# A change to a kernel

A Trainium2 kernel in Tile. Each change is traced through the code before it is run; then its result is given, and at the end why.

## The inputs

From the reference program:

~~~python
D_MODEL = 1024
BATCH = 1
SEQ = 512
DEPTH = 1
EPS = 1e-6
D_FF = 2816
FFN_RES_WEIGHT = 0.5
CONV_DIM = D_MODEL
CONV_K = 3
GLA_HEADS = 4
GLA_DK = D_MODEL // 2 // GLA_HEADS
GLA_DV = D_MODEL // GLA_HEADS
GLA_QK = GLA_HEADS * GLA_DK
GLA_V = GLA_HEADS * GLA_DV
GATE_RANK = 16
GATE_TAU = 16.0
CHUNK = 64
IN_SIZES = (CONV_DIM, CONV_DIM, CONV_DIM, GLA_QK, GLA_QK, GLA_V, GATE_RANK, GLA_V, D_MODEL, D_MODEL)
IN_COLS = sum(IN_SIZES)
SPLIT_POINTS = tuple(int(s) for s in np.cumsum(IN_SIZES)[:-1])
GRID_W = 64
NA_HEADS = 8
NA_HEAD_DIM = 64
NA_WIDTH = NA_HEADS * NA_HEAD_DIM
NA_ROWS = 8
NA_COLS = 16
RET_HEADS = 4
RET_QK_DIM = 64
RET_V_DIM = 2 * RET_QK_DIM
RET_QK_WIDTH = RET_HEADS * RET_QK_DIM
RET_V_WIDTH = RET_HEADS * RET_V_DIM
RET_CHUNK = 128
ROPE_BASE = 10000.0
MIX_WIDTH = NA_WIDTH + RET_V_WIDTH
IN_WIDTH = 3 * NA_WIDTH + 2 * RET_QK_WIDTH + 2 * RET_V_WIDTH
D_FF_2 = 4 * D_MODEL
NEG = -1e30
F32 = jnp.float32
_drawn_inputs = setup_inputs
def setup_inputs(seed=0):
    out = dict(first_inputs(seed))
    for name, value in second_inputs(seed + 1).items():
        if name != "x":
            out[name + "_2"] = value
    return out
def setup_inputs(seed=0):
    import zlib
    import numpy as np
    out = dict(_drawn_inputs(seed))
    spreads = {}
    factors = {'norm_ffn1_g': 3.689,
     'gate_b': 3.791,
     'gla_norm_g': 8.0,
     'norm_ffn2_g': 6.05,
     'na_rpb_2': 127.178,
     'ret_norm_gain_2': 18.836,
     'norm_mix_2': 3.119,
     'norm_mlp_2': 9.711,
     'norm_final_2': 19.085}
    for name, (base, spread) in spreads.items():
        noise = np.random.default_rng([zlib.crc32(name.encode()), seed]).standard_normal(out[name].shape)
        drawn = base * np.exp(spread * noise) if base else spread * noise
        out[name] = __import__('jax').numpy.asarray(drawn.astype(out[name].dtype))
    for name, factor in factors.items():
        out[name] = (out[name] * factor).astype(out[name].dtype)
    return out
~~~

## The kernel

This version passes the check below. Parts that the changes do not touch are left out, as marked.

~~~python
from collections import deque
from contextlib import ExitStack
import numpy as np
import concourse.bass as bass
import concourse.tile as tile
from concourse import mybir
from concourse._compat import with_exitstack
F32 = mybir.dt.float32
F32R = mybir.dt.float32r
I32 = mybir.dt.int32
AF = mybir.ActivationFunctionType
ALU = mybir.AluOpType
AX = mybir.AxisListType
P = 128
S = 512
D = 1024
KD = 8
DFF = 2816
KF = 22
DFF2 = 4096
# ... lines 21 to 26 stand in the diff
C_GB, C_RG, C_DEC, C_N = 88, 92, 96, 104
class Group:
    def __init__(self, w, kt, ops, evac, tok=False, pre=None):
        self.w, self.kt, self.ops, self.evac = w, kt, ops, evac
# ... lines 31 to 36 stand in the diff
        nc = self.nc = tc.nc
        self.const = ctx.enter_context(tc.tile_pool(name="const", bufs=1))
        self.big = ctx.enter_context(tc.tile_pool(name="big", bufs=1))
        self.small = ctx.enter_context(tc.tile_pool(name="small", bufs=4))
        self.wp = ctx.enter_context(tc.tile_pool(name="wp", bufs=3))
        self.ps = ctx.enter_context(tc.tile_pool(name="ps", bufs=5, space=bass.MemoryType.PSUM))
        self.pm = ctx.enter_context(tc.tile_pool(name="pm", bufs=2, space=bass.MemoryType.PSUM))
        self.po = ctx.enter_context(tc.tile_pool(name="po", bufs=1, space=bass.MemoryType.PSUM))
        self.free_slots = deque(range(NSLOT))
# ... lines 46 to 52 stand in the diff
        a = self.big.tile(list(shape), dt, tag=f"s{s}", name=f"s{s}")
        self.slot_of[id(a)] = (s, a)
        return a
    def drop(self, *tiles):
        for a in tiles:
            s, _ = self.slot_of.pop(id(a))
            self.free_slots.append(s)
    def sm(self, n, tag, dt=F32):
        return self.small.tile([P, n], dt, tag=tag, name=tag)
    def acc(self):
        return self.ps.tile([P, S], F32, tag="acc", name="acc")
    def ma(self):
# ... lines 65 to 80 stand in the diff
        raw = self.wp.tile([P, 1024], F32, tag="raw", name="raw")
        self.nc.sync.dma_start(
            out=raw[:, :nk * wide].rearrange("p (k n) -> p k n", k=nk), in_=g.w[:, k0:k0 + nk, :]
        )
        return raw
    def split_w(self, c, raw):
        g, k0, nk = c
        n = nk * (512 if g.tok else P * len(g.ops))
        hi = self.wp.tile([P, 1024], F32R, tag="hi", name="hi")
        lo = self.wp.tile([P, 1024], F32R, tag="lo", name="lo")
# ... lines 91 to 93 left out
    def run(self):
# ... lines 95 to 97 left out
        for i, (g, k0, nk) in enumerate(chunks):
# ... lines 99 to 109 left out
            for kk in range(nk):
                k = k0 + kk
                st, sp = k == 0, k == g.kt - 1
# ... lines 113 to 121 left out
                else:
                    for m, op in enumerate(g.ops):
                        xh, xl = op[k]
                        o = (kk * len(g.ops) + m) * P
                        wh, wl = hi[:, o:o + P], lo[:, o:o + P]
# ... lines 127 to 134 stand in the diff
            self.pump()
    def col(self, name, m):
        c = GAIN[name] + m
        return self.cst[:, c:c + 1]
    def split(self, src, scale=None):
        nc = self.nc
        hi, lo = self.t(F32R), self.t(F32R)
# ... lines 142 to 148 left out
    def square_sum(self, total, src, scale=1.0):
# ... lines 150 to 154 left out
        sq = self.t()
        nc.scalar.activation(sq, src, AF.Square, scale=scale)
# ... lines 157 to 165 left out
        for _ in range(3):
# ... lines 167 to 169 left out
    def col_sums(self, ps, c0, total):
        for b in range(4):
            a = total[:, b * P:b * P + P]
            self.nc.tensor.matmul(ps[:, c0 + b:c0 + b + 1], lhsT=a, rhs=self.ones[:, 0:1], start=True, stop=True)
    def row(self, y):
        nc = self.nc
        dg = self.t()
        nc.vector.tensor_tensor(
            dg.rearrange("p (b j) -> p b j", b=4),
            self.ident.unsqueeze(1).to_broadcast([P, 4, P]),
            y.unsqueeze(2).to_broadcast([P, 4, P]), ALU.mult,
        )
        return dg
    def spread(self, dg):
        nc = self.nc
        ps = self.ma()
        nc.tensor.matmul(ps, lhsT=self.ones, rhs=dg, start=True, stop=True)
        self.drop(dg)
        r = self.t()
# ... lines 189 to 195 stand in the diff
        m = self.sm(4, "nm")
        y = self.sm(4, "ny")
        self.nc.vector.tensor_scalar(m, ps[:, 0:4], 1.0 / D, EPS, ALU.mult, ALU.add)
        if mode == "twice":
# ... lines 200 to 204 left out
        if mode == "twice":
# ... lines 206 to 210 left out
            v.tensor_scalar(m3, m2[:, 4:8], 1.0, EPS, ALU.mult, ALU.add)
            self.rsqrt(z, m3)
            s = self.sm(4, "ns")
            v.tensor_tensor(s, z, y, ALU.mult)
# ... lines 215 to 227 stand in the diff
    def gate_up(j):
        def evac(ps):
            c.finish(box["gen"])
            r = box["R"]
# ... lines 232 to 244 left out
        def evac(ps):
            for i in range(2):
                m = 2 * g + i
                nc.vector.scalar_tensor_tensor(x[m], ps[i], 0.5, x[m], ALU.mult, ALU.add)
                if g == 3 and i == 0:
                    for j in range(KF):
                        c.drop(*h[j])
                after(m)
# ... lines 253 to 257 left out
class Next:
    def __init__(self, c, x, gain, mode="plain"):
        self.c, self.x, self.gain, self.mode = c, x, gain, mode
        self.xs, self.box, self.tot = {}, {}, [None, None]
    def __call__(self, m):
        c = self.c
        if self.gain is not None:
            g = c.gfm[:, m:m + 1] if self.mode == "twice" else c.col(self.gain, m)
            self.xs[m] = c.split(self.x[m], g)
        self.tot[0] = c.square_sum(self.tot[0], self.x[m])
# ... lines 268 to 276 stand in the diff
    q, k, v, on, cs, os_, m1, ms, cf = {}, {}, {}, {}, {}, {}, {}, {}, {}
    gl = {}
    B64 = lambda a: a.rearrange("p (n c) -> p n c", c=64)
    wide = lambda a: a.unsqueeze(2).to_broadcast([P, 8, 64])
    def qk(g):
        def evac(ps):
            c.finish(box["gen"])
            for i in range(2):
                dst, j, scale = (q, 2 * g + i, P ** -0.5) if g < 2 else (k, 2 * g - 4 + i, 1.0)
                dst[j] = c.t()
                nc.vector.scalar_tensor_tensor(dst[j], ps[i], scale, box["R"], ALU.mult, ALU.mult)
        return evac
    def glr(ps):
        gl["lr"] = c.t()
        nc.vector.tensor_tensor(gl["lr"], ps[0], box["R"], ALU.mult)
    def values(g):
        def evac(ps):
            for b in range(4):
# ... lines 295 to 302 stand in the diff
        one = c.ones[:, 0:1]
# ... lines 304 to 310 stand in the diff
            gb = c.cst[:, C_GB + h:C_GB + h + 1]
            a_.activation(e, ps, AF.Abs, bias=gb)
# ... lines 313 to 338 stand in the diff
            st[h, 0] = None
            o[h] = (c.t(), c.t())
        def part_a(h, pr):
            qr, kr, ks, qi, dec = prep[h]
# ... lines 343 to 348 left out
            kt = c.t(shape=(P, P))
            a_.activation(kt, ps[:, P:2 * P], AF.Copy)
            live[h, pr] = (sc, kt)
        def part_b(h, pr):
            sc, kt = live[h, pr]
            dec = prep[h][4]
# ... lines 355 to 371 left out
        def part_c(h, pr):
# ... lines 373 to 387 left out
            for d in range(2):
                a_.activation(o[h][d][:, pr * P:pr * P + P], ps[:, P * d:P * d + P], AF.Copy)
            for ch in (2 * pr, 2 * pr + 1):
                s = st.pop((h, ch))
                if s is not None:
# ... lines 393 to 446 stand in the diff
            a, y = c.t(), c.t()
            nc.vector.tensor_tensor(a, ps[0], r, ALU.mult)
            nc.vector.tensor_tensor(a, ps[1], a, ALU.mult)
# ... lines 450 to 457 left out
    def conv_out(g):
        def evac(ps):
            for i in range(2):
                m = 2 * g + i
                nc.vector.tensor_tensor(cf[m], ps[i], cf[m], ALU.mult)
                cs[m] = c.split(cf[m])
                c.drop(cf[m])
# ... lines 465 to 472 stand in the diff
            nc.vector.tensor_tensor(s, ps[1], s, ALU.mult)
            m1[j] = s
            if j == KD - 1:
                for m in range(KD):
                    c.drop(*cs[m])
# ... lines 478 to 483 stand in the diff
                nc.vector.tensor_tensor(s, ps[i], box["R"], ALU.mult)
                nc.scalar.activation(s, s, AF.Silu)
                nc.gpsimd.tensor_tensor(s, s, on[m], ALU.mult)
                c.drop(on[m])
                os_[m] = c.split(s)
                c.drop(s)
        return evac
    def merge_gla(j):
        def evac(ps):
            s = c.t()
            nc.vector.tensor_tensor(s, ps[0], box["R"], ALU.mult)
# ... lines 495 to 505 left out
        def evac(ps):
            for i in range(2):
                m = 2 * g + i
                nc.vector.tensor_tensor(x[m], ps[i], x[m], ALU.add)
                if m == KD - 1:
                    for j in range(KD):
                        c.drop(*ms[j])
                after(m)
# ... lines 514 to 519 left out
        c.plan.append(Group(w_v[g], KD, [xs], values(g), tok=True))
# ... lines 521 to 524 left out
    for j in range(KD):
        c.plan.append(Group(w[next(it)], KD, [xs, cs], merge_conv(j)))
    for g in range(4):
        c.plan.append(Group(w[next(it)], KD, [xs, xs], gate_o(g)))
    for j in range(KD):
# ... lines 530 to 684 stand in the diff
            sc = 1.0 if kind == "q" else 0.125
            v_.scalar_tensor_tensor(a, ps[0], sc, box["S"], ALU.mult, ALU.mult)
            v_.scalar_tensor_tensor(b, ps[1], sc, box["S"], ALU.mult, ALU.mult)
            p_.tensor_tensor(t, a, cos, ALU.mult)
            p_.tensor_tensor(u, b, sin, ALU.mult)
            v_.tensor_tensor(t, t, u, ALU.subtract)
            p_.tensor_tensor(a, a, sin, ALU.mult)
            p_.tensor_tensor(u, b, cos, ALU.mult)
            v_.tensor_tensor(a, a, u, ALU.add)
# ... lines 694 to 761 stand in the diff
            if j == 3:
                v_.tensor_tensor(sd, ps, lo, ALU.mult)
            elif j:
                v_.tensor_tensor(sd[:, 0:n], ps[:, 0:n], lo[:, 384 - n:384], ALU.mult)
# ... lines 766 to 768 left out
        def part_b(h, j):
            if j == 0:
                outs[h] = c.mc()
            sd = sds.pop((h, j))
            nc.tensor.matmul(outs[h], lhsT=rv[j][:, h * P:h * P + P], rhs=sd, start=j == 0, stop=j == 3)
# ... lines 774 to 820 stand in the diff
                m = 2 * g + i
                v_.tensor_tensor(x[m], ps[i], x[m], ALU.add)
                if m == KD - 1:
                    for j in range(KD):
# ... lines 825 to 839 stand in the diff
    nc = c.nc
    xs, box = src.xs, src.box
    HT = DFF2 // P // 2
    for half in range(2):
        h = {}
        def up(g, h=h, half=half):
            def evac(ps):
# ... lines 847 to 849 left out
                    nc.vector.tensor_tensor(z, ps[i], box["R"], ALU.mult)
# ... lines 851 to 859 left out
            def evac(ps):
                for i in range(2):
                    m = 2 * g + i
                    nc.vector.tensor_tensor(x[m], ps[i], x[m], ALU.add)
                    if g == 3 and i == 0:
                        for j in range(HT):
                            c.drop(*h[j])
                    if half == 1:
                        after(m)
# ... lines 869 to 877 left out
):
# ... lines 879 to 881 left out
    c.cst = c.const.tile([P, C_N], F32, name="cst")
    c.ident = c.const.tile([P, P], F32, name="ident")
    c.ones = c.const.tile([P, P], F32, name="ones")
    c.mask = c.const.tile([P, P], I32, name="mask")
# ... lines 886 to 891 stand in the diff
    x = {}
    for m in range(KD):
        x[m] = c.t()
        nc.sync.dma_start(out=x[m], in_=xt[m])
    nc.scalar.dma_start(out=c.ident, in_=ident)
    nc.scalar.dma_start(out=c.mask, in_=mask)
# ... lines 898 to 903 stand in the diff
        nc.gpsimd.memset(t, 0.0)
    nc.vector.tensor_tensor(c.gfm, c.cst[:, GAIN["gf"]:GAIN["gf"] + 8], c.cst[:, GAIN["gm2"]:GAIN["gm2"] + 8], ALU.mult)
# ... lines 906 to 925 left out
def _pack(w, cols, wide=256, rows=None):
    k = w.shape[0] // P
    g = len(cols) // wide
    return np.ascontiguousarray(w[:, cols].reshape(k, P, g, wide).transpose(2, 1, 0, 3))
def _tiles(*starts):
    return np.concatenate([np.arange(s, s + P) for s in starts])
def _layout(i):
# ... lines 933 to 936 left out
    dec = np.concatenate([f["ret_decay_fwd_2"][0], f["ret_decay_bwd_2"][0]])
# ... lines 938 to 948 left out
    nm = np.zeros((P, 7, 16), np.float32)
# ... lines 950 to 958 left out
    wide = np.zeros((8, 15, 63 + 16), np.float32)
# ... lines 960 to 968 left out
    a["cos"] = np.tile(np.cos(ang).T, (4, 1))
    a["sin"] = np.tile(np.sin(ang).T, (4, 1))
# ... lines 971 to 976 left out
    cb, cc, cu, q, k, v, lr, r, ga, gb = np.cumsum([0, D, D, D, 512, 512, D, 16, D, D]).tolist()
# ... lines 978 to 988 left out
    a["mix_w"] = np.concatenate(parts)
    a["mix_v"] = _pack(w, np.arange(v, v + D), 512)
    lrw = np.zeros((D, P), np.float32)
    lrw[:, :16] = w[:, lr:lr + 16]
# ... lines 993 to 1001 stand in the diff
    return {n: np.ascontiguousarray(v) for n, v in a.items()}
_INS = [
    "xt", "cst", "ident", "mask", "nmask", "gwu", "rpbw", "cos", "sin", "dist", "f1_gu", "f1_dn", "mix_w",
    "mix_v", "mix_glr", "f2_gu", "f2_dn", "at_w", "at_rv", "at_out", "up", "dn",
]
_OUT = ((KD, P, S), "float32")
def kernel(**inputs):
# ... lines 1009 to 1013 left out
    for name in _INS:
        arr = laid[name]
        arrays[f"in_{name}_dram"] = arr
        args.append(nc.dram_tensor(f"in_{name}_dram", arr.shape, mybir.dt.from_np(arr.dtype), kind="ExternalInput").ap())
    args.append(nc.dram_tensor("out_0_dram", _OUT[0], mybir.dt.from_np(np.dtype(_OUT[1])), kind="ExternalOutput").ap())
# ... lines 1019 to 1022 left out
~~~

## The check

Each version is built for the chip and then run in the instruction-level simulator with its race detector on. The run must end, and the outputs must be finite and agree with the reference within bounds. A version can fail by a data race, a semaphore race, a deadlock, NaN or inf, wrong values, a read of memory that it has not written, or a refusal by the build. The simulator fills memory that was never written with NaN and refuses most reads of bytes that still belong to an earlier tile. Tile gives a tile its slot at its first write; tiles of one tag take their slots in the order in which the code first writes them, while other ready work may be reordered; a deadlock over slots is found when the kernel is built. The race detector takes semaphore waits and drains, with what follows from them, as order. Queue order serves between TensorE's matmuls and transposes, except in the row-tile case below; on another engine it does not order a compute instruction's write after an earlier compute instruction's read, whatever the distance. It also counts as data races, when nothing orders them, two engines on one PSUM bank and 32-partition quadrant, reads included; two matmuls from different row tiles of one tiling mode into one bank and quadrant; and two Pool instructions in which different Q7 cores both read or both write the same 16 partitions, the cores being counted from each operand's start partition. A wait on an engine's compute instruction covers its earlier compute instructions. Most reads of SBUF or PSUM bytes last written under another tensor's name are refused, padding included.

## Change 1, to the kernel above

~~~diff
--- before.py
+++ after.py
@@ -21,6 +21,7 @@
 EPS = 1e-6
 MAGIC = float(0x5F3759DF)
 NSLOT = 78
+RET_STEP, NA_FIRST, NA_STEP, NA_HALF = 2, 8, 1.3, 25
 GAIN = {
     n: i * 8 for i, n in enumerate(["g1", "gm", "g3", "gf", "gm2", "gp", "gl", "gn", "cw0", "cw1", "cw2"])
 }
@@ -31,6 +32,14 @@
         self.tok, self.pre = tok, pre
         step = 2 if tok else 4
         self.chunks = [(k, min(step, kt - k)) for k in range(0, kt, step)]
+def timeline(events):
+    events = sorted(events, key=lambda e: e[0])
+    now = 0
+    for at, f in events:
+        while now < at:
+            now += 1
+            yield
+        f()
 class Core:
     def __init__(self, ctx, tc):
         self.tc = tc
@@ -46,7 +55,7 @@
         self.slot_of = {}
         self.low = NSLOT
         self.plan = []
-        self.side = deque()
+        self.side = []
     def t(self, dt=F32, shape=(P, S)):
         s = self.free_slots.popleft()
         self.low = min(self.low, len(self.free_slots))
@@ -65,16 +74,18 @@
         return self.pm.tile([P, S], F32, tag="ma", name="ma")
     def mc(self):
         return self.po.tile([P, S], F32, tag="mc", name="mc")
-    def pump(self, n=1):
-        while n and self.side:
+    def pump(self):
+        for gen in list(self.side):
             try:
-                next(self.side[0])
-                n -= 1
+                next(gen)
             except StopIteration:
-                self.side.popleft()
+                self.side.remove(gen)
+    def spawn(self, gen):
+        self.side.append(gen)
+        return gen
     def finish(self, gen):
         while gen in self.side:
-            self.pump(1)
+            self.pump()
     def load(self, c):
         g, k0, nk = c
         wide = 512 if g.tok else P * len(g.ops)
@@ -127,8 +138,7 @@
                         nc.tensor.matmul(g.acc[m], lhsT=wh, rhs=xh, start=st, stop=False)
                         nc.tensor.matmul(g.acc[m], lhsT=wh, rhs=xl, start=False, stop=False)
                         nc.tensor.matmul(g.acc[m], lhsT=wl, rhs=xh, start=False, stop=sp)
-                    if kk % 2 == 1 or k == g.kt - 1:
-                        self.pump()
+                    self.pump()
             if k0 + nk == g.kt:
                 g.evac(g.acc)
         while self.side:
@@ -189,7 +199,8 @@
         nc.scalar.activation(r, ps, AF.Copy)
         return r
     def norm(self, box, totals, mode="plain"):
-        yield
+        for _ in range(4):
+            yield
         ps = self.ma()
         for n, a in enumerate(totals):
             self.col_sums(ps, 4 * n, a)
@@ -215,13 +226,32 @@
             box["s"] = s
         dg = self.row(y)
         dg2 = self.row(s) if mode == "twice" else None
-        yield
+        for _ in range(3):
+            yield
         box["R"] = self.spread(dg)
         if dg2 is not None:
             box["S"] = self.spread(dg2)
-def next_input(c, src, m, gain, xs, tot):
-    xs[m] = c.split(src, c.col(gain, m))
-    tot[0] = c.square_sum(tot[0], src)
+def log_decay(c):
+    v_, a_ = c.nc.vector, c.nc.scalar
+    z = c.cst[:, C_DEC:C_DEC + 8]
+    y, w2, t, u = (c.sm(8, f"lg{i}") for i in range(4))
+    a_.activation(y, z, AF.Exp)
+    v_.tensor_scalar(t, y, -1.0, 2.0, ALU.mult, ALU.add)
+    v_.reciprocal(t, t)
+    v_.tensor_tensor(t, t, y, ALU.mult)
+    v_.tensor_tensor(w2, t, t, ALU.mult)
+    v_.tensor_scalar(u, w2, 1.0 / 19, 1.0 / 17, ALU.mult, ALU.add)
+    for n in (15, 13, 11, 9, 7, 5, 3, 1):
+        v_.tensor_tensor(u, u, w2, ALU.mult)
+        v_.tensor_scalar(u, u, 1.0 / n, None, ALU.add)
+    v_.tensor_tensor(u, u, t, ALU.mult)
+    v_.tensor_scalar(c.lg, u, -2.0, None, ALU.mult)
+    v_.tensor_scalar(t, y, -1.0, 1.0, ALU.mult, ALU.add)
+    a_.activation(w2, t, AF.Ln)
+    near = c.sm(8, "lgi", I32)
+    v_.tensor_scalar(near, y, 0.5, None, ALU.is_gt)
+    v_.copy_predicated(c.lg, near, w2)
+    v_.tensor_scalar(c.nlg, c.lg, -1.0, None, ALU.mult)
 def plan_swiglu(c, w_gu, w_down, x, xs, box, gain, after):
     nc = c.nc
     h = {}
@@ -268,9 +298,7 @@
         if self.mode == "twice":
             self.tot[1] = c.square_sum(self.tot[1], self.x[m], c.col("gf", m))
         if m == KD - 1:
-            gen = c.norm(self.box, [a for a in self.tot if a is not None], self.mode)
-            self.box["gen"] = gen
-            c.side.append(gen)
+            self.box["gen"] = c.spawn(c.norm(self.box, [a for a in self.tot if a is not None], self.mode))
 def plan_mixer(c, w, w_v, w_glr, x, src, gwu, after):
     nc = c.nc
     xs, box = src.xs, src.box
@@ -295,8 +323,7 @@
                 v[b, g] = c.t()
                 nc.scalar.activation(v[b, g], ps[b], AF.Copy, scale=box["y"][:, b:b + 1])
             if g == 1:
-                gl["gen"] = gla()
-                c.side.append(gl["gen"])
+                gl["gen"] = c.spawn(gla())
         return evac
     def gla():
         v_, a_, p_ = nc.vector, nc.scalar, nc.gpsimd
@@ -304,7 +331,7 @@
         units = [(h, pr) for h in range(4) for pr in range(4)]
         st, live, prep, o = {}, {}, {}, {}
         ysum = c.sm(16, "gm")
-        def prepare(h):
+        def prep1(h):
             ps = c.ma()
             nc.tensor.matmul(ps, lhsT=gwu[:, h * P:h * P + P], rhs=gl["lr"][0:16, :], start=True, stop=True)
             z, e = c.t(), c.t()
@@ -313,26 +340,28 @@
             v_.tensor_scalar(z, ps, gb, 0.0, ALU.add, ALU.min)
             a_.activation(e, e, AF.Exp, scale=-1.0)
             a_.activation(e, e, AF.Ln, bias=one)
-            yield
-            v_.tensor_tensor(z, z, e, ALU.subtract)
-            b = e
+            prep[h] = (z, e)
+        def prep2(h):
+            z, b = prep[h]
+            v_.tensor_tensor(z, z, b, ALU.subtract)
             v_.tensor_tensor_scan(b, c.reset, z, 0.0, ALU.mult, ALU.add)
             b3 = B64(b)
             ref, last = b3[:, :, 31], b3[:, :, 63]
             er, dec = c.sm(8, "er"), c.sm(8, "dec")
+            v_.tensor_tensor(B64(z), b3, wide(ref), ALU.subtract)
+            ep, em = c.t(), c.t()
             a_.activation(er, ref, AF.Exp, scale=1.0 / 16)
             a_.activation(dec, last, AF.Exp, scale=1.0 / 16)
-            ep, em = c.t(), c.t()
-            v_.tensor_tensor(B64(z), b3, wide(ref), ALU.subtract)
             a_.activation(ep, z, AF.Exp, scale=1.0 / 16)
             a_.activation(em, z, AF.Exp, scale=-1.0 / 16)
-            yield
             v_.tensor_tensor(B64(z), wide(last), b3, ALU.subtract)
             a_.activation(z, z, AF.Exp, scale=1.0 / 16)
+            prep[h] = (ep, em, z, b, er, dec)
+        def prep3(h):
+            ep, em, z, qi, er, dec = prep[h]
             p_.tensor_tensor(ep, ep, q[h], ALU.mult)
             v_.tensor_tensor(em, em, k[h], ALU.mult)
             v_.tensor_tensor(z, z, k[h], ALU.mult)
-            qi = b
             v_.tensor_tensor(B64(qi), B64(ep), wide(er), ALU.mult)
             c.drop(q[h], k[h])
             prep[h] = (ep, em, z, qi, dec)
@@ -393,54 +422,51 @@
                     c.drop(s)
             if pr == 3:
                 c.drop(*prep[h][:4])
-                tot = c.square_sum(None, o[h][0])
-                tot = c.square_sum(tot, o[h][1])
-                yield
-                yield
-                pt = c.ma()
-                c.col_sums(pt, 0, tot)
-                c.drop(tot)
-                v_.tensor_scalar(ysum[:, 4 * h:4 * h + 4], pt[:, 0:4], 1.0 / 256, EPS, ALU.mult, ALU.add)
-        nc.scalar.preload_act_table_set("natural_log_exp_and_others")
-        pend = deque()
-        for h in range(5):
-            if h < 4:
-                for _ in prepare(h):
-                    yield
-                    if pend:
-                        for f in pend.popleft():
-                            yield from f()
-                yield
-            if h < 4:
-                for pr in range(4):
-                    part_a(h, pr)
-                    yield
-                    part_b(h, pr)
-                    yield
-                    pend.append([lambda h=h, pr=pr: part_c(h, pr)])
-                    if len(pend) > 1 or pr == 3:
-                        for f in pend.popleft():
-                            yield from f()
-        while pend:
-            for f in pend.popleft():
-                yield
-                yield from f()
-        for b in range(4):
-            for g in range(2):
-                c.drop(v[b, g])
-        c.drop(gl["lr"])
-        yield
-        y = c.sm(16, "gy")
-        c.rsqrt(y, ysum)
-        for h in range(4):
-            dg = c.row(y[:, 4 * h:4 * h + 4])
-            yield
-            r = c.spread(dg)
+        def head_sum(h):
+            tot = c.square_sum(None, o[h][0])
+            live[h] = c.square_sum(tot, o[h][1])
+        def head_mean(h):
+            pt = c.ma()
+            tot = live.pop(h)
+            c.col_sums(pt, 0, tot)
+            c.drop(tot)
+            v_.tensor_scalar(ysum[:, 4 * h:4 * h + 4], pt[:, 0:4], 1.0 / 256, EPS, ALU.mult, ALU.add)
+        def head_roots():
+            live["y"] = c.sm(16, "gy")
+            c.rsqrt(live["y"], ysum)
+            for b in range(4):
+                for g in range(2):
+                    c.drop(v[b, g])
+            c.drop(gl["lr"])
+        def head_row(h):
+            live[h] = c.row(live["y"][:, 4 * h:4 * h + 4])
+        def head_scale(h):
+            r = c.spread(live.pop(h))
             for d in range(2):
                 t = o[h][d]
                 v_.scalar_tensor_tensor(t, t, c.col("gl", 2 * h + d), r, ALU.mult, ALU.mult)
                 on[2 * h + d] = t
             c.drop(r)
+        nc.scalar.preload_act_table_set("natural_log_exp_and_others")
+        ev = []
+        step = 4
+        for h in range(4):
+            t0 = 14 + 4 * step * h
+            ev += [(t0 - 13, lambda h=h: prep1(h)), (t0 - 9, lambda h=h: prep2(h)), (t0 - 5, lambda h=h: prep3(h))]
+            for pr in range(4):
+                t = t0 + step * pr
+                ev += [
+                    (t, lambda h=h, pr=pr: part_a(h, pr)),
+                    (t + 3, lambda h=h, pr=pr: part_b(h, pr)),
+                    (t + 6, lambda h=h, pr=pr: part_c(h, pr)),
+                ]
+            t = t0 + 4 * step + 4
+            ev += [(t, lambda h=h: head_sum(h)), (t + 5, lambda h=h: head_mean(h))]
+        t += 7
+        ev += [(t, head_roots), (t + 1, c.log_decay)]
+        for h in range(4):
+            ev += [(t + 2 + 2 * h, lambda h=h: head_row(h)), (t + 5 + 2 * h, lambda h=h: head_scale(h))]
+        return timeline(ev)
     def conv(m):
         def evac(ps):
             r = box["R"]
@@ -465,8 +491,6 @@
         return evac
     def merge_conv(j):
         def evac(ps):
-            if j == 0:
-                c.finish(gl["gen"])
             s = c.t()
             nc.vector.tensor_tensor(s, ps[0], box["R"], ALU.mult)
             nc.scalar.activation(s, s, AF.Sigmoid)
@@ -478,6 +502,7 @@
         return evac
     def gate_o(g):
         def evac(ps):
+            c.finish(gl["gen"])
             for i in range(2):
                 m = 2 * g + i
                 s = c.t()
@@ -530,155 +555,54 @@
         c.plan.append(Group(w[next(it)], KD, [xs, os_], merge_gla(j)))
     for g in range(4):
         c.plan.append(Group(w[next(it)], KD, [ms, ms], proj(g)))
+MIX_ORDER = (4, 5, 0, 1, 6, 7, 2, 3)
 def plan_attention(c, w, w_rv, w_out, x, src, rpbw, dram, after):
     nc = c.nc
     xs, box = src.xs, src.box
     v_, a_, p_ = nc.vector, nc.scalar, nc.gpsimd
-    nq, nk, nv, nvt, rr, rv, rg, ms = {}, {}, {}, {}, {}, {}, {}, {}
-    st = {}
+    nq, nk, nv, nvt, rr, rv, ms = {}, {}, {}, {}, {}, {}, {}
+    st, dw, o = {}, {}, {}
+    at = {m: i for i, m in enumerate(MIX_ORDER)}
     perm_n = lambda a: a.rearrange("p (r b c) -> p r b c", b=4, c=16)
     perm_p = lambda a: a.rearrange("p (b r c) -> p r b c", b=4, c=16)
     BLOCKS = [(0, 2), (0, 3), (1, 3), (2, 2)]
     def new_x(m):
         v_.scalar_tensor_tensor(x[m], x[m], c.col("gf", m), box["R"], ALU.mult, ALU.mult)
-    def qk(g):
+        if m == KD - 1:
+            c.drop(box["R"])
+    def distances():
+        d = {}
+        lg = c.lg
+        def load():
+            d[0], d[1] = c.t(), c.t()
+            nc.sync.dma_start(out=d[0], in_=dram["dist"][:, 0:512])
+            nc.sync.dma_start(out=d[1], in_=dram["dist"][:, 384:896])
+            st["cos"], st["sin"] = c.t(), c.t()
+            nc.sync.dma_start(out=st["cos"], in_=dram["cos"])
+            nc.sync.dma_start(out=st["sin"], in_=dram["sin"])
+            nc.scalar.preload_act_table_set("natural_log_exp_and_others")
+        def terms(h, i):
+            u, e = c.t(), c.t()
+            a_.activation(u, d[i], AF.Relu, scale=c.nlg[:, h:h + 1])
+            a_.activation(e, d[i], AF.Relu, scale=lg[:, 4 + h:5 + h])
+            p_.tensor_tensor(e, e, u, ALU.add)
+            c.drop(u)
+            dw[h, i] = e
+        def expo(h, i):
+            a_.activation(dw[h, i], dw[h, i], AF.Exp, scale=-1.0)
+            if (h, i) == (3, 1):
+                c.drop(d[0], d[1])
+        ev = [(0, load)]
+        for n in range(8):
+            h, i = divmod(n, 2)
+            ev += [(4 + 3 * n, lambda h=h, i=i: terms(h, i)), (8 + 3 * n, lambda h=h, i=i: expo(h, i))]
+        return timeline(ev)
+    def rotary(kind):
         def evac(ps):
             c.finish(box["gen"])
-            for i in range(2):
-                dst, j = (nq, 2 * g + i) if g < 2 else (nk, 2 * g - 4 + i)
-                dst[j] = c.t()
-                v_.tensor_tensor(perm_p(dst[j]), perm_n(ps[i]), perm_n(box["S"]), ALU.mult)
-                new_x(2 * g + i)
-            if g == 3:
-                c.drop(box["R"])
-        return evac
-    def na_values(g):
-        def evac(ps):
-            for i in range(2):
-                nvt[2 * g + i] = c.t()
-                v_.tensor_tensor(perm_p(nvt[2 * g + i]), perm_n(ps[i]), perm_n(box["S"]), ALU.mult)
-            if g == 1:
-                st["na"] = attend()
-                c.side.append(st["na"])
-        return evac
-    def attend():
-        units = [(h, b) for h in range(8) for b in range(4)]
-        nc.scalar.preload_act_table_set("natural_log_exp_and_others")
-        live, bias = {}, {}
-        out = {}
-        def load_bias(h):
-            t = c.t()
-            b4 = t[:, 0:384].rearrange("p (d q) -> p d q", d=3)
-            for r in range(8):
-                nc.sync.dma_start(
-                    out=b4[16 * r:16 * r + 16], in_=rpbw[:, h, :, (7 - r) * 16:(15 - r) * 16]
-                )
-            bias[h] = t
-        def mask_bias(h):
-            t = bias[h]
-            mid, ends = c.t(), c.t()
-            spans = [(ends[:, 0:256], 0, 128, 2), (mid[:, 0:384], 2, 0, 3), (ends[:, 256:512], 5, 0, 2)]
-            for o, mb, bo, n in spans:
-                p_.tensor_tensor(
-                    o.rearrange("p (k r c) -> p k r c", k=n, c=16),
-                    t[:, bo:bo + n * P].rearrange("p (k r c) -> p k r c", k=n, c=16),
-                    c.nmask[:, mb * 16:(mb + n) * 16].rearrange("p (k c) -> p k c", c=16).unsqueeze(2).to_broadcast([P, n, 8, 16]),
-                    ALU.add,
-                )
-            c.drop(t)
-            bias[h] = (mid, ends)
-        def part_a(h, b):
-            k0, n = BLOCKS[b]
-            w_ = n * P
-            if b == 0:
-                mask_bias(h)
-                if h + 2 < 8:
-                    load_bias(h + 2)
-            mid, ends = bias[h]
-            bm = mid[:, 0:w_] if b in (1, 2) else ends[:, 0:256] if b == 0 else ends[:, 256:512]
-            r = slice(64 * (h % 2), 64 * (h % 2) + 64)
-            ps = c.ma()
-            nc.tensor.matmul(ps[:, 0:w_], lhsT=nq[h // 2][r, b * P:b * P + P], rhs=nk[h // 2][r, k0 * P:k0 * P + w_], start=True, stop=True)
-            e = c.t()
-            mx, sm, rc = c.sm(1, "mx"), c.sm(1, "sm"), c.sm(1, "rc")
-            v_.scalar_tensor_tensor(e[:, 0:w_], ps[:, 0:w_], 0.125, bm, ALU.mult, ALU.add)
-            v_.tensor_reduce(mx, e[:, 0:w_], AX.X, ALU.max, negate=True)
-            a_.activation(e[:, 0:w_], e[:, 0:w_], AF.Exp, bias=mx, accum_out=sm)
-            v_.reciprocal(rc, sm)
-            p_.tensor_scalar(e[:, 0:w_], e[:, 0:w_], rc, 1.0, ALU.mult, ALU.mult)
-            live[h, b] = e
-            if b == 3:
-                c.drop(mid, ends)
-        def part_b(h, b):
-            k0, n = BLOCKS[b]
-            e = live[h, b]
-            ps = c.ma()
-            for i in range(n):
-                nc.tensor.transpose(ps[:, i * P:i * P + P], e[:, i * P:i * P + P], c.ident)
-            a_.activation(e[:, 0:n * P], ps[:, 0:n * P], AF.Copy)
-        def part_c(h, b):
-            k0, n = BLOCKS[b]
-            e = live.pop((h, b))
-            j, r = h // 2, slice(64 * (h % 2), 64 * (h % 2) + 64)
-            if h % 2 == 0 and b == 0:
-                out[j] = c.mc()
-            for i in range(n):
-                nc.tensor.matmul(
-                    out[j][r, b * P:b * P + P], lhsT=nv[k0 + i][:, h * 64:h * 64 + 64], rhs=e[:, i * P:i * P + P],
-                    start=i == 0, stop=i == n - 1,
-                )
-            c.drop(e)
-            if h % 2 == 1 and b == 3:
-                hi, lo = c.t(F32R), c.t(F32R)
-                ps = out.pop(j).rearrange("p (b r c) -> p r b c", b=4, c=16)
-                a_.activation(perm_n(hi), ps, AF.Copy)
-                v_.tensor_tensor(perm_n(lo), ps, perm_n(hi.bitcast(F32)), ALU.subtract)
-                ms[j] = (hi, lo)
-        load_bias(0)
-        load_bias(1)
-        for b in range(4):
-            yield
-            ps = c.ma()
-            for j in range(4):
-                nc.tensor.transpose(ps[:, j * P:j * P + P], nvt[j][:, b * P:b * P + P], c.ident)
-            nv[b] = c.t()
-            a_.activation(nv[b], ps, AF.Copy)
-        for j in range(4):
-            c.drop(nvt[j])
-        yield
-        for i in range(len(units) + 2):
-            if i < len(units):
-                part_a(*units[i])
-            if 0 <= i - 1 < len(units):
-                part_b(*units[i - 1])
-            if i >= 2:
-                part_c(*units[i - 2])
-            yield
-        for b in range(4):
-            c.drop(nq[b], nk[b], nv[b])
-    def decay():
-        lg = c.sm(8, "lg")
-        z = c.cst[:, C_DEC:C_DEC + 8]
-        y, w2, t, u = (c.sm(8, f"lg{i}") for i in range(4))
-        a_.activation(y, z, AF.Exp)
-        v_.tensor_scalar(t, y, -1.0, 2.0, ALU.mult, ALU.add)
-        v_.reciprocal(t, t)
-        v_.tensor_tensor(t, t, y, ALU.mult)
-        v_.tensor_tensor(w2, t, t, ALU.mult)
-        v_.tensor_scalar(u, w2, 1.0 / 19, 1.0 / 17, ALU.mult, ALU.add)
-        for n in (15, 13, 11, 9, 7, 5, 3, 1):
-            v_.tensor_tensor(u, u, w2, ALU.mult)
-            v_.tensor_scalar(u, u, 1.0 / n, None, ALU.add)
-        v_.tensor_tensor(u, u, t, ALU.mult)
-        v_.tensor_scalar(lg, u, -2.0, None, ALU.mult)
-        v_.tensor_scalar(t, y, -1.0, 1.0, ALU.mult, ALU.add)
-        a_.activation(w2, t, AF.Ln)
-        big = c.sm(8, "lgi", I32)
-        v_.tensor_scalar(big, y, 0.5, None, ALU.is_gt)
-        v_.copy_predicated(lg, big, w2)
-        return lg
-    def rotary(kind):
-        def evac(ps):
+            if kind == "q":
+                st["dist"] = c.spawn(distances())
+                c.pump()
             a, b = c.t(), c.t()
             t, u = c.t(), c.t()
             cos, sin = st["cos"], st["sin"]
@@ -694,68 +618,29 @@
             c.drop(b, u)
             dst = [c.t(), c.t()]
             for h in range(4):
-                d, o = dst[h // 2], 64 * (h % 2)
-                nc.sync.dma_start(out=d[o:o + 32, :], in_=t[32 * h:32 * h + 32, :])
-                nc.sync.dma_start(out=d[o + 32:o + 64, :], in_=a[32 * h:32 * h + 32, :])
+                d, r = dst[h // 2], 64 * (h % 2)
+                nc.sync.dma_start(out=d[r:r + 32, :], in_=t[32 * h:32 * h + 32, :])
+                nc.sync.dma_start(out=d[r + 32:r + 64, :], in_=a[32 * h:32 * h + 32, :])
             c.drop(t, a)
             rr[kind] = dst
             if kind == "k":
                 c.drop(cos, sin)
         return evac
-    def load_rotary():
-        st["cos"], st["sin"] = c.t(), c.t()
-        nc.sync.dma_start(out=st["cos"], in_=dram["cos"])
-        nc.sync.dma_start(out=st["sin"], in_=dram["sin"])
     def ret_values(ps):
         for b in range(4):
             rv[b] = c.t()
             a_.activation(rv[b], ps[b], AF.Copy, scale=box["s"][:, b:b + 1])
-    def ret_gate(g):
-        def evac(ps):
-            if g == 1:
-                c.finish(st["na"])
-            for i in range(2):
-                s = c.t()
-                v_.tensor_tensor(s, ps[i], box["S"], ALU.mult)
-                rg[2 * g + i] = s
-            if g == 1:
-                for i in range(4):
-                    a_.activation(rg[i], rg[i], AF.Silu)
-                c.drop(box["S"])
-                for m in range(KD):
-                    c.drop(*xs[m])
-                st["ret"] = retain()
-                c.finish(st["na"])
-                for _ in st["ret"]:
-                    pass
-        return evac
+        c.finish(st["dist"])
+        st["ret"] = c.spawn(retain())
     def retain():
-        nc.scalar.preload_act_table_set("natural_log_exp_and_others")
-        lg = decay()
-        d0, d1 = c.t(), c.t()
-        nc.sync.dma_start(out=d0, in_=dram["dist"][:, 0:512])
-        nc.sync.dma_start(out=d1, in_=dram["dist"][:, 384:896])
-        nlg = c.sm(8, "nlg")
-        v_.tensor_scalar(nlg, lg, -1.0, None, ALU.mult)
-        dw, o, cen, sds, outs = {}, {}, {}, {}, {}
-        def weigh(h):
-            dw[h] = []
-            for d in (d0, d1):
-                u, e = c.t(), c.t()
-                v_.tensor_scalar(u, d, 0.0, lg[:, h:h + 1], ALU.max, ALU.mult)
-                v_.tensor_scalar(e, d, 0.0, nlg[:, 4 + h:5 + h], ALU.min, ALU.mult)
-                v_.tensor_tensor(e, e, u, ALU.add)
-                a_.activation(e, e, AF.Exp)
-                c.drop(u)
-                dw[h].append(e)
+        sds, outs, sq = {}, {}, {}
+        sums = c.sm(16, "gm")
         def part_a(h, j):
-            if j == 0 and h + 1 < 4:
-                weigh(h + 1)
             r = slice(64 * (h % 2), 64 * (h % 2) + 64)
             ps = c.ma()
             nc.tensor.matmul(ps, lhsT=rr["k"][h // 2][r, j * P:j * P + P], rhs=rr["q"][h // 2][r, :], start=True, stop=True)
             sd = c.t()
-            lo, hi = dw[h]
+            lo, hi = dw[h, 0], dw[h, 1]
             n = j * P
             if j < 3:
                 v_.tensor_tensor(sd[:, n:], ps[:, n:], hi[:, 0:512 - n], ALU.mult)
@@ -774,47 +659,173 @@
             c.drop(sd)
             if j == 3:
                 o[h] = c.t()
-                a_.activation(o[h], outs[h], AF.Copy)
+                a_.activation(o[h], outs.pop(h), AF.Copy)
         def centre(h):
             ps = c.ma()
-            nc.tensor.matmul(ps, lhsT=c.ones, rhs=o[h], start=True, stop=True)
-            v_.scalar_tensor_tensor(o[h], ps, -1.0 / P, o[h], ALU.mult, ALU.add)
-            cen[h] = c.square_sum(None, o[h])
+            nc.tensor.matmul(ps, lhsT=c.centre, rhs=o[h], start=True, stop=True)
+            a_.activation(o[h], ps, AF.Copy)
+            sq[h] = c.square_sum(None, o[h])
+        def spreads(h):
+            ps = c.ma()
+            c.col_sums(ps, 0, sq[h])
+            c.drop(sq[h])
+            v_.tensor_scalar(sums[:, 4 * h:4 * h + 4], ps[:, 0:4], 1.0 / P, EPS, ALU.mult, ALU.add)
+        def roots():
+            st["y"] = c.sm(16, "gy")
+            c.rsqrt(st["y"], sums)
+            for b in range(4):
+                c.drop(rv[b])
+            c.drop(*rr["q"], *rr["k"])
+        def rows(h):
+            sq[h] = c.row(st["y"][:, 4 * h:4 * h + 4])
         def scale(h):
+            r = c.spread(sq[h])
+            v_.scalar_tensor_tensor(o[h], o[h], c.cst[:, C_RG + h:C_RG + h + 1], r, ALU.mult, ALU.mult)
+            c.drop(r)
+        ev = []
+        for h in range(4):
+            for j in range(4):
+                t = RET_STEP * (4 * h + j)
+                ev += [(t, lambda h=h, j=j: part_a(h, j)), (t + 3, lambda h=h, j=j: part_b(h, j))]
+            ev += [(t + 6, lambda h=h: centre(h)), (t + 11, lambda h=h: spreads(h))]
+        t += 12
+        ev.append((t, roots))
+        for h in range(4):
+            ev += [(t + 2 + 2 * h, lambda h=h: rows(h)), (t + 5 + 2 * h, lambda h=h: scale(h))]
+        return timeline(ev)
+    def ret_gate(g):
+        def evac(ps):
+            if g == 1:
+                c.finish(st["ret"])
+            rg = [c.t(), c.t()]
+            for i in range(2):
+                v_.tensor_tensor(rg[i], ps[i], box["S"], ALU.mult)
+                a_.activation(rg[i], rg[i], AF.Silu)
+            if g == 1:
+                c.drop(box["S"])
+                for m in range(KD):
+                    c.drop(*xs[m])
+            else:
+                st["rg"] = rg
+                return
+            for h, r in enumerate(st["rg"] + rg):
+                p_.tensor_tensor(r, r, o[h], ALU.mult)
+                ms[at[4 + h]] = c.split(r)
+                c.drop(r, o[h])
+            c.finish(st["na"])
+        return evac
+    def heads(kind):
+        def evac(ps):
+            for i, (dst, j) in enumerate(kind):
+                dst[j] = c.t()
+                v_.tensor_tensor(perm_p(dst[j]), perm_n(ps[i]), perm_n(box["S"]), ALU.mult)
+            if (len(nq), len(nvt)) == (1, 2):
+                st["na"] = c.spawn(attend())
+            if new_left:
+                for _ in range(2):
+                    new_x(new_left.pop(0))
+        return evac
+    new_left = list(range(KD))
+    def attend():
+        units = [(h, b) for h in range(8) for b in range(4)]
+        nc.scalar.preload_act_table_set("natural_log_exp_and_others")
+        live, bias = {}, {}
+        out = {}
+        def load_bias(h):
+            t = c.t()
+            b4 = t[:, 0:384].rearrange("p (d q) -> p d q", d=3)
+            for r in range(8):
+                nc.sync.dma_start(
+                    out=b4[16 * r:16 * r + 16], in_=rpbw[:, h, :, (7 - r) * 16:(15 - r) * 16]
+                )
+            bias[h] = t
+        def mask_bias(h):
+            t = bias[h]
+            mid, ends = c.t(), c.t()
+            spans = [(ends[:, 0:256], 0, 128, 2), (mid[:, 0:384], 2, 0, 3), (ends[:, 256:512], 5, 0, 2)]
+            for d, mb, bo, n in spans:
+                p_.tensor_tensor(
+                    d.rearrange("p (k r c) -> p k r c", k=n, c=16),
+                    t[:, bo:bo + n * P].rearrange("p (k r c) -> p k r c", k=n, c=16),
+                    c.nmask[:, mb * 16:(mb + n) * 16].rearrange("p (k c) -> p k c", c=16).unsqueeze(2).to_broadcast([P, n, 8, 16]),
+                    ALU.add,
+                )
+            c.drop(t)
+            bias[h] = (mid, ends)
+        def values(half, b):
             ps = c.ma()
-            c.col_sums(ps, 0, cen[h])
-            c.drop(cen[h])
-            m, y = c.sm(4, "nm"), c.sm(4, "ny")
-            v_.tensor_scalar(m, ps[:, 0:4], 1.0 / P, EPS, ALU.mult, ALU.add)
-            c.rsqrt(y, m)
-            cen[h] = c.row(y)
-            v_.scalar_tensor_tensor(o[h], o[h], c.cst[:, C_RG + h:C_RG + h + 1], rg[h], ALU.mult, ALU.mult)
-        def close(h):
-            r = c.spread(cen[h])
-            v_.tensor_tensor(o[h], o[h], r, ALU.mult)
-            ms[4 + h] = c.split(o[h])
-            c.drop(o[h], r, rg[h])
-        weigh(0)
-        yield
-        units = [(h, j) for h in range(4) for j in range(4)]
-        todo = {}
-        for i in range(len(units) + 12):
-            if i < len(units):
-                part_a(*units[i])
-            if i == len(units):
-                c.drop(d0, d1)
-            if 2 <= i < len(units) + 2:
-                h, j = units[i - 2]
-                part_b(h, j)
-                if j == 3:
-                    todo[i + 1], todo[i + 3], todo[i + 6] = (centre, h), (scale, h), (close, h)
-            if i in todo:
-                f, h = todo.pop(i)
-                f(h)
-            yield
+            for j in range(2):
+                nc.tensor.transpose(ps[:, j * P:j * P + P], nvt[2 * half + j][:, b * P:b * P + P], c.ident)
+            if half == 0:
+                nv[b] = c.t()
+            a_.activation(nv[b][:, 256 * half:256 * half + 256], ps[:, 0:256], AF.Copy)
+            if b == 3:
+                c.drop(nvt[2 * half], nvt[2 * half + 1])
+        def part_a(h, b):
+            k0, n = BLOCKS[b]
+            w_ = n * P
+            mid, ends = bias[h]
+            bm = mid[:, 0:w_] if b in (1, 2) else ends[:, 0:256] if b == 0 else ends[:, 256:512]
+            r = slice(64 * (h % 2), 64 * (h % 2) + 64)
+            ps = c.ma()
+            nc.tensor.matmul(ps[:, 0:w_], lhsT=nq[h // 2][r, b * P:b * P + P], rhs=nk[h // 2][r, k0 * P:k0 * P + w_], start=True, stop=True)
+            e = c.t()
+            mx, sm, rc = c.sm(1, "mx"), c.sm(1, "sm"), c.sm(1, "rc")
+            v_.scalar_tensor_tensor(e[:, 0:w_], ps[:, 0:w_], 0.125, bm, ALU.mult, ALU.add)
+            v_.tensor_reduce(mx, e[:, 0:w_], AX.X, ALU.max, negate=True)
+            a_.activation(e[:, 0:w_], e[:, 0:w_], AF.Exp, bias=mx, accum_out=sm)
+            live[h, b] = (e, sm, rc)
+            if b == 3:
+                c.drop(mid, ends)
+                if h % 2:
+                    c.drop(nq[h // 2], nk[h // 2])
+        def norm(h, b):
+            e, sm, rc = live[h, b]
+            w_ = BLOCKS[b][1] * P
+            v_.reciprocal(rc, sm)
+            p_.tensor_scalar(e[:, 0:w_], e[:, 0:w_], rc, 1.0, ALU.mult, ALU.mult)
+        def part_b(h, b):
+            k0, n = BLOCKS[b]
+            e = live[h, b][0]
+            ps = c.ma()
+            for i in range(n):
+                nc.tensor.transpose(ps[:, i * P:i * P + P], e[:, i * P:i * P + P], c.ident)
+            a_.activation(e[:, 0:n * P], ps[:, 0:n * P], AF.Copy)
+        def part_c(h, b):
+            k0, n = BLOCKS[b]
+            e = live.pop((h, b))[0]
+            j, r = h // 2, slice(64 * (h % 2), 64 * (h % 2) + 64)
+            if h % 2 == 0 and b == 0:
+                out[j] = c.mc()
+            for i in range(n):
+                nc.tensor.matmul(
+                    out[j][r, b * P:b * P + P], lhsT=nv[k0 + i][:, h * 64:h * 64 + 64], rhs=e[:, i * P:i * P + P],
+                    start=i == 0, stop=i == n - 1,
+                )
+            c.drop(e)
+            if h % 2 == 1 and b == 3:
+                hi, lo = c.t(F32R), c.t(F32R)
+                ps = out.pop(j).rearrange("p (b r c) -> p r b c", b=4, c=16)
+                a_.activation(perm_n(hi), ps, AF.Copy)
+                v_.tensor_tensor(perm_n(lo), ps, perm_n(hi.bitcast(F32)), ALU.subtract)
+                ms[at[j]] = (hi, lo)
+            if (h, b) == (7, 3):
+                for k in range(4):
+                    c.drop(nv[k])
+        ev = [(0, lambda: load_bias(0)), (1, lambda: load_bias(1))]
         for b in range(4):
-            c.drop(rv[b])
-        c.drop(*rr["q"], *rr["k"])
+            ev += [(b, lambda b=b: values(0, b)), (NA_HALF + b, lambda b=b: values(1, b))]
+        for i, (h, b) in enumerate(units):
+            t = NA_FIRST + int(NA_STEP * i)
+            if b == 0:
+                ev.append((t - 4, lambda h=h: mask_bias(h)))
+                if h + 2 < 8:
+                    ev.append((t, lambda h=h: load_bias(h + 2)))
+            ev += [
+                (t, lambda h=h, b=b: part_a(h, b)), (t + 2, lambda h=h, b=b: norm(h, b)),
+                (t + 4, lambda h=h, b=b: part_b(h, b)), (t + 6, lambda h=h, b=b: part_c(h, b)),
+            ]
+        return timeline(ev)
     def proj(g):
         def evac(ps):
             for i in range(2):
@@ -825,15 +836,15 @@
                         c.drop(*ms[j])
                 after(m)
         return evac
-    for g in range(4):
-        c.plan.append(Group(w[g], KD, [xs, xs], qk(g)))
+    x2 = [xs, xs]
+    c.plan.append(Group(w[0], KD, x2, rotary("q")))
+    c.plan.append(Group(w[1], KD, x2, rotary("k")))
+    c.plan.append(Group(w_rv, KD, [xs], ret_values, tok=True))
+    kinds = [[(nq, 0), (nk, 0)], [(nvt, 0), (nvt, 1)], [(nq, 1), (nk, 1)], [(nq, 2), (nk, 2)], [(nvt, 2), (nvt, 3)], [(nq, 3), (nk, 3)]]
+    for i, kind in enumerate(kinds):
+        c.plan.append(Group(w[2 + i], KD, x2, heads(kind)))
     for g in range(2):
-        c.plan.append(Group(w[4 + g], KD, [xs, xs], na_values(g), pre=load_rotary if g else None))
-    c.plan.append(Group(w[6], KD, [xs, xs], rotary("q")))
-    c.plan.append(Group(w[7], KD, [xs, xs], rotary("k")))
-    c.plan.append(Group(w_rv, KD, [xs], ret_values, tok=True))
-    for g in range(2):
-        c.plan.append(Group(w[8 + g], KD, [xs, xs], ret_gate(g)))
+        c.plan.append(Group(w[8 + g], KD, x2, ret_gate(g)))
     for g in range(4):
         c.plan.append(Group(w_out[g], KD, [ms, ms], proj(g)))
 def plan_mlp(c, w_up, w_down, x, src, after):
@@ -886,6 +897,10 @@
     c.nmask = c.const.tile([P, 112], F32, name="nmask")
     c.sct = [c.const.tile([P, P], F32, name=f"sct{i}") for i in range(2)]
     c.gfm = c.const.tile([P, 8], F32, name="gfm")
+    c.lg = c.const.tile([P, 8], F32, name="lg")
+    c.nlg = c.const.tile([P, 8], F32, name="nlg")
+    c.centre = c.const.tile([P, P], F32, name="centre")
+    c.log_decay = lambda: log_decay(c)
     c.reset = c.const.tile([P, S], F32, name="reset")
     gw = c.const.tile([16, S], F32, name="gw")
     nc.sync.dma_start(out=c.cst, in_=cst)
@@ -898,6 +913,7 @@
     nc.scalar.dma_start(out=c.nmask, in_=nmask)
     nc.scalar.dma_start(out=gw, in_=gwu)
     nc.vector.memset(c.ones, 1.0)
+    nc.gpsimd.tensor_scalar(c.centre, c.ident, 1.0, -1.0 / P, ALU.mult, ALU.add)
     nc.gpsimd.memset(c.reset, 1.0)
     nc.gpsimd.memset(c.reset.rearrange("p (n c) -> p n c", c=64)[:, :, 0:1], 0.0)
     for t in c.sct:
@@ -993,9 +1009,10 @@
     a["mix_glr"] = _pack(lrw, np.arange(P), P)[0]
     w = f["w_in_2"][0]
     rot = np.concatenate([np.arange(h * 64 + o, h * 64 + o + 32) for o in (0, 32) for h in range(4)])
-    a["at_w"] = _pack(w, np.concatenate([np.arange(1536), 1536 + rot, 1792 + rot, np.arange(2560, 3072)]))
+    heads = _tiles(0, 512, 1024, 1152, 128, 640, 256, 768, 1280, 1408, 384, 896)
+    a["at_w"] = _pack(w, np.concatenate([1536 + rot, 1792 + rot, heads, np.arange(2560, 3072)]))
     a["at_rv"] = _pack(w, np.arange(2048, 2560), 512)[0]
-    a["at_out"] = _pack(f["w_out_2"][0], np.arange(D))
+    a["at_out"] = _pack(f["w_out_2"][0], np.arange(D))[:, :, list(MIX_ORDER)]
     a["up"] = _pack(f["w_up_2"][0], np.arange(DFF2))
     wd = f["w_down_2"][0]
     a["dn"] = np.concatenate([_pack(wd[:DFF2 // 2], np.arange(D)), _pack(wd[DFF2 // 2:], np.arange(D))])
~~~

### Trace

1. Hunks in order.
- Constants: `RET_STEP`, `NA_FIRST`, `NA_STEP`, `NA_HALF`.
- `timeline` runs timed closures; `side` becomes a list; `pump` advances every generator.
- `run` pumps at each kk.
- `norm` waits longer; `next_input` goes; `log_decay` writes `c.lg`, `c.nlg`.
- `gla` is split into prep1/2/3 and head_* events (tags gm, gy, er, dec; banks ma).
- `gate_o` now finishes gla, `merge_conv` no longer does.
- Attention: new group order, `distances`, `rotary`, `retain`, `ret_gate`, `heads`, `attend`, `MIX_ORDER`.
- New const tiles `lg`, `nlg`, `centre`; host packing of `at_w` and `at_out`.

2. `timeline`: the first `next` runs events at 0 and yields with now=1, so the n-th `next` runs time n-1. `pump` walks `list(self.side)`, so removal is safe. `finish` is called only from evac functions, never inside a generator. Every lambda binds its loop variable by default argument.

3. gla: head h has t0 = 14+16h. Head 0: prep1 at 1, prep2 at 5, prep3 at 9, part_a at 14, 18, 22, 26, part_b three later, part_c six later, the last at 32. head_sum is at 34, head_mean at 39. Head 3: t0=62, last part_c 80, head_sum 82, head_mean 87, `head_roots` 89, `log_decay` 90, rows 91 to 97, scales 94 to 100. Each follows its producer. prep2 stores six items, prep3 unpacks six and stores five, and `part_a` unpacks five in the order (ep, em, z, qi, dec). `c.drop(*prep[h][:4])` drops the same four tiles.

4. Does part_c(h,0) now running before part_b(h,1) break a state? part_c(h,pr) reads only states 2pr and 2pr+1, which part_b(h,pr) or earlier code has written, so part_c needs nothing from a later part_b. It pops states 2pr and 2pr+1. The body of part_b is left out; no printed line shows the next pair reading a popped entry.

5. `c.lg`: written at event 90 of gla, which `c.finish(gl["gen"])` completes before the attention groups. All of `lg` is written by the `-2.0` scale, then predicated; `nlg` follows. The readers in `terms` come later under the same names, so Tile orders them.

6. Decay sign. The old exponent was max(d,0)·lg + min(d,0)·nlg[4+h], with lg negative. The new u = Relu(d·nlg) is its first term negated, e = Relu(d·lg[4+h]) its second negated, and Exp takes scale -1. They are equal. dw[h,0] and dw[h,1] use d0 and d1 as `lo, hi` did. `distances` starts with a pump, so cos and sin are allocated and loaded before the q rotary uses them. `ret_values` finishes it before retain.

7. `centre` = ident - 1/128, symmetric, so the matmul yields o minus its mean over partitions. Pool reads SBUF `ident` after its DMA and writes SBUF, which is legal. Scaling by gain, rsqrt row and later Silu gate is the same product as before. sums for head 3 are written at 41 and `roots` runs at 42; rows 44 to 50, scales 47 to 53.

8. Columns: w[0], w[1] are rotary q, k. Then tiles 0,512 / 1024,1152 / 128,640 / 256,768 / 1280,1408 / 384,896 match `kinds` one by one, and w[8], w[9] are the gate. `_pack` returns (group, partition, k, n), so `[:, :, list(MIX_ORDER)]` permutes k; position i holds tile MIX_ORDER[i], and `at` is its inverse. ms[at[j]] and ms[at[4+h]] agree.

9. Attend's inputs. Each 8-k group pumps eight times. Retain starts after w_rv. Attend is spawned once, at (1,2), after w[3], so attend time 0 is retain time 16. values(0,b) at 0 to 3 use nvt 0,1. nvt 2,3 arrive after time 23 and are used at 25 to 28. Pair 1 arrives after 7 and head 2 starts at 18; pair 2 arrives after 15 and head 4 starts at 28; pair 3 arrives after 31 and head 6 starts at 39. Head 4's part_c at 34 needs the second half of nv, complete at 28. mask_bias(0) at 4 follows load at 0, and mask_bias(2) at 14 follows load at 8.

10. The one-slot bank `mc` is shared by retain and attend. outs[3] is first written at retain 27, finished by part_b(3,3) at 33 and copied there. out[0] is first written at attend 14, which is retain 30, between them. Is that a deadlock? The first-write order outs[3], out[0] is the code's order. out[0]'s matmul must wait for the release of outs[3], which needs part_b(3,2), part_b(3,3) and the Copy. These need sd tiles whose ma banks are freed by VectorE; none reads out[0]. Other ready work may pass the blocked matmul.

11. Can ma or a big slot close that loop? The ma tiles between 30 and 33 are evacuated by VectorE or ScalarE with no need of out[0]. e(0,0), dropped in the blocked part_c, goes to the tail of a FIFO. Live then: x 8, xs 16, R and S, dw 2, rr 4, rv 4, o 3, nq/nk 4, nv 4, biases about 6, e and sd about 7: near 60 of 78. About 18 allocations must pass before its reuse; fewer occur by 33. The loop stays open.

12. Slot counts elsewhere: the gla peak near time 63 is x 8, xs 16, R, v 8, lr, o 8, two preps 8, cs 8, cf 1, with states, scores and temporaries about 11: near 70 of 78. The hidden conv temporaries leave some uncertainty.

13. PSUM hazards: retain's and attend's K=64 score matmuls each fill their own ma tile, so different row tiles do not share a live bank. part_c uses K=128 with disjoint column blocks; each block's group closes before the next start. The Trainium skill says `first_mm` clears a bank × quadrant's bits, which hurts only open groups; none is open.

14. Small tags: sm and rc live for two events, about two units, against four buffers; dec holds two heads. gm and gy have one live use per stage. SBUF growth is 576 bytes of const, with the lg and nlg small tags removed.

15. Removed waits: R is dropped by new_x(7), the last of two calls per group over four head groups, after all readers. S and xs are dropped at the second gate, after `finish(st["ret"])`; remaining attend work uses neither. `finish(st["na"])` precedes proj.

16. Forecast: the riskiest new access is out[0] taking the `mc` bank while outs[3] is open; it closes because part_b(3,3) and its `a_.activation(o[h], outs.pop(h), AF.Copy)` do not depend on it. No certain fault was found; slot exhaustion or a slot cycle is the remaining doubt. A pass is expected.

Verdict before the run: it passes the check (chance of passing: 72 in 100).

### Result

The version deadlocked.

~~~text
DeadlockException: Deadlock detected!
Tile mc_9603 (needed by I-9604, InstMatmult from kernel.py::801) is waiting for a slot of tag 'mc' (without tag= or offset=, a tile's tag is its name) of pool 'po' (bufs=1); all of that tag's slots are held by mc_9520.
Tile raw_9871 (needed by I-9872, InstDMACopy from kernel.py::93) is waiting for a slot of tag 'raw' (without tag= or offset=, a tile's tag is its name) of pool 'wp' (bufs=3); all of that tag's slots are held by raw_9533, raw_9656, raw_9765.
If the tiles on a line above must be live at the same time, raise bufs= for their tag or give some of them another tag.
  line 1036, in kernel: with tile.TileContext(nc) as tc:
~~~

## Trying a fix

Pool `po` has one `mc` slot: `mc_9603`, first written by matmul I-9604, waits for `mc_9520`. Recounted, `outs[3]` opens at retain time 27 (24+3); `part_b(3, 3)` and its releasing Copy come at 33. Attend starts 16 pumps after retain, so `out[0]`, first written by `part_c(0, 0)` at 8+6=14, falls at retain 30. Step 10 saw the overlap but trusted later matmuls to pass the blocked one; the deadlock shows they did not. The `raw` line is likely the backlog: weight splits wait behind the stalled TensorE. `NA_FIRST` = 8 sets it off. The repair must place `out[0]` after 33: 12 gives 16+12+6=34. A second `mc` buffer would exceed eight PSUM banks (5+2+1) unless `ps` gave one up. Successive `outs` and successive `out` do not overlap.

~~~diff
--- before.py
+++ after.py
@@ -22,5 +22,5 @@
 MAGIC = float(0x5F3759DF)
 NSLOT = 78
-RET_STEP, NA_FIRST, NA_STEP, NA_HALF = 2, 8, 1.3, 25
+RET_STEP, NA_FIRST, NA_STEP, NA_HALF = 2, 12, 1.3, 25
 GAIN = {
     n: i * 8 for i, n in enumerate(["g1", "gm", "g3", "gf", "gm2", "gp", "gl", "gn", "cw0", "cw1", "cw2"])
~~~

`outs[3]` is copied at retain 33, before `out[0]` is first written at 34, so the two no longer overlap in code order. Every attend unit moves four pumps later, after its inputs; `finish(st["na"])` still drains it before `proj`. Head pairs 0 to 2 stay live four pumps longer, about 61 of 78 slots by count. Small tags keep their spacing. A numerical or race fault hidden by the failed build is the main doubt; a pass is likelier. Chance of passing: 80 in 100.

The patched version passed the check.

The build now ends and the check passes, so 34 after 33 is enough; the patched version was not run on a chip. The "must" in the try is too strict: with 11 both events fall at retain 33, where `pump` steps `retain` before `attend`, so the Copy would still stand first in code order; 11 was not run. The patch cures the fault for the check by keeping the two tiles apart in code order. It gives up overlap: recounted, the last `finish(st["na"])` drains attend times 48 to 58 instead of 48 to 54. Nothing ties `NA_FIRST` to `RET_STEP`, so a larger `RET_STEP` can bring the overlap back.

## Why change 1 failed

The kernel enters `tc.manual_schedule()` (in the lines left out), so each engine issues its instructions in the order written; with a one-slot tag a tile then cannot get its slot if the release of the tile before it needs work that stands behind its own first write on the same engine, because that work may not pass a matmul with no slot. Before the change, `c.finish(st["na"])` stood before `for _ in st["ret"]`, so attention's last `mc` tile was copied out before `retain` ran.

On a chip. The build stops while the instructions are being ordered, so no program exists and nothing reaches a chip.

The trace in hindsight. Step 10 found the very overlap (27, 30, 33) and then dismissed it with "Other ready work may pass the blocked matmul." That reordering is not allowed here: `tc.manual_schedule()` makes TensorE issue its matmuls in the order written. The printed `self.po` with `bufs=1`, and the first write of `out[0]` between the first and last matmul of `outs[3]`, already showed a slot requested before its release in code order.

Step 11 asked only whether `ma` or big slots close the loop and wrongly concluded that it stays open, and step 16 built the pass on step 10.

Step 15 lists removed waits but not the `c.finish(st["na"])` that had stood before the loop over `retain`. The event times in steps 9 and 10 recount correctly, and the patched version rests on them: moving `out[0]` past 33 was enough.

To carry over. When two generators that ran one after the other are interleaved, list each shared tag's first write and last use in code order. Under `tc.manual_schedule()`, if a tile is first written while all the tag's slots belong to tiles whose release needs work that comes later on the same engine, no reordering saves the build.
